# State-space mixer: channel-major partition layout for the scan operands with merged DRAM loads, plus a new mixing schedule and token order in the last projection chunk

A Trainium2 kernel in Tile, reviewed for correctness before it was run.

## The reference

~~~python
import math
import jax, jax.numpy as jnp
from jax import lax
import numpy as np
D_MODEL = 1024
BATCH = 1
SEQ = 512
DEPTH = 1
D_MIX = D_MODEL
D_SSM = D_MIX // 2
SSM_GROUP = 16
N_SSM_GROUPS = D_SSM // SSM_GROUP
SSM_STATE = 64
D_ATTN = D_MIX - D_SSM
HEAD_DIM = 64
N_HEADS = D_ATTN // HEAD_DIM
N_KV_HEADS = 2
KV_REP = N_HEADS // N_KV_HEADS
D_KV = N_KV_HEADS * HEAD_DIM
D_IN = D_SSM + D_ATTN + 2 * D_KV
WINDOW = 128
BLOCK = WINDOW
ROPE_THETA = 500000.0
ROPE_DIM = HEAD_DIM // 4
D_FF = ((8 * D_MODEL // 3 + 255) // 256) * 256
RES_HALF = 0.5
EPS = 1e-6
NEG_INF = -1e30
DT_MIN = 1e-3
DT_MAX = 1e-1
kernel_name = "hymba_s5_swa_sink_macaron"
F32 = jnp.float32
def rms_norm(x, g):
    xf = x.astype(F32)
    y = xf * lax.rsqrt(jnp.mean(xf * xf, axis=-1, keepdims=True) + EPS)
    return (y * g.astype(F32)).astype(x.dtype)
def swiglu(h, w_gate, w_up, w_down):
    return (jax.nn.silu(h @ w_gate) * (h @ w_up)) @ w_down
def rope_tables(L):
    half = ROPE_DIM // 2
    inv_freq = ROPE_THETA ** (-jnp.arange(half, dtype=F32) * 2.0 / ROPE_DIM)
    ang = jnp.arange(L, dtype=F32)[:, None] * inv_freq[None, :]
    return jnp.cos(ang), jnp.sin(ang)
def partial_rope(t, cos, sin):
    half = ROPE_DIM // 2
    c = cos[None, :, None, :]
    s = sin[None, :, None, :]
    t1 = t[..., :half].astype(F32)
    t2 = t[..., half:ROPE_DIM].astype(F32)
    rot = jnp.concatenate([t1 * c - t2 * s, t2 * c + t1 * s], axis=-1).astype(t.dtype)
    return jnp.concatenate([rot, t[..., ROPE_DIM:]], axis=-1)
def s5_mixer(u, A_re, A_im, log_dt, B_re, B_im, C_re, C_im, D, w_glu, b_glu):
    Bsz, L, _ = u.shape
    uf = u.astype(F32).reshape(Bsz, L, N_SSM_GROUPS, SSM_GROUP)
    lam = lax.complex(A_re.astype(F32), A_im.astype(F32))
    dt = jnp.exp(log_dt.astype(F32))[:, None]
    lam_bar = jnp.exp(lam * dt)
    zoh = (lam_bar - 1.0) / lam
    B_bar = zoh[..., None] * lax.complex(B_re.astype(F32), B_im.astype(F32))
    bu = lax.complex(jnp.einsum('blgc,gpc->blgp', uf, B_bar.real),
                     jnp.einsum('blgc,gpc->blgp', uf, B_bar.imag))
    a = jnp.broadcast_to(lam_bar, (1, L) + lam_bar.shape)
    def combine(left, right):
        a_l, b_l = left
        a_r, b_r = right
        return a_l * a_r, a_r * b_l + b_r
    _, states = lax.associative_scan(combine, (a, bu), axis=1)
    y = (jnp.einsum('blgp,gcp->blgc', states.real, C_re.astype(F32))
         - jnp.einsum('blgp,gcp->blgc', states.imag, C_im.astype(F32)))
    y = y + D.astype(F32).reshape(N_SSM_GROUPS, SSM_GROUP) * uf
    y = jax.nn.gelu(y.reshape(Bsz, L, D_SSM))
    y = y * jax.nn.sigmoid(y @ w_glu.astype(F32) + b_glu.astype(F32))
    return y.astype(u.dtype)
def swa_sink_attention(q, k, v, sinks):
    Bsz, L = q.shape[:2]
    nb = L // BLOCK
    qb = q.reshape(Bsz, nb, BLOCK, N_KV_HEADS, KV_REP, HEAD_DIM)
    def band(t):
        tb = t.reshape(Bsz, nb, BLOCK, N_KV_HEADS, HEAD_DIM)
        prev = jnp.pad(tb[:, :-1], ((0, 0), (1, 0), (0, 0), (0, 0), (0, 0)))
        return jnp.concatenate([prev, tb], axis=2)
    kw, vw = band(k), band(v)
    scale = 1.0 / math.sqrt(HEAD_DIM)
    scores = jnp.einsum('bnqkrd,bnskd->bnkrqs', qb, kw).astype(F32) * scale
    qi = jnp.arange(BLOCK)[:, None]
    sj = jnp.arange(2 * BLOCK)[None, :]
    diff = qi + BLOCK - sj
    in_band = (diff >= 0) & (diff < WINDOW)
    blk = jnp.arange(nb)[:, None, None]
    k_valid = (blk * BLOCK - BLOCK + sj[None]) >= 0
    mask = in_band[None] & k_valid
    scores = jnp.where(mask[None, :, None, None], scores, NEG_INF)
    sink = sinks.astype(F32).reshape(N_KV_HEADS, KV_REP)[None, None, :, :, None, None]
    sink = jnp.broadcast_to(sink, scores.shape[:-1] + (1,))
    probs = jax.nn.softmax(jnp.concatenate([scores, sink], axis=-1), axis=-1)[..., :-1]
    out = jnp.einsum('bnkrqs,bnskd->bnqkrd', probs.astype(v.dtype), vw)
    return out.reshape(Bsz, L, N_HEADS * HEAD_DIM)
def setup_inputs(seed: int = 0) -> dict:
    key = jax.random.key(seed)
    ks = jax.random.split(key, 32)
    nrm = lambda k, shape, s: jax.random.normal(k, shape, F32) * s
    gain = lambda k, n: 1.0 + 0.02 * jax.random.normal(k, (DEPTH, n), F32)
    P, G, C = SSM_STATE, N_SSM_GROUPS, SSM_GROUP
    a_im = math.pi * jnp.broadcast_to(jnp.arange(P, dtype=F32), (DEPTH, G, P))
    return {
        "x": jax.random.normal(ks[0], (BATCH, SEQ, D_MODEL), F32),
        "ffn1_norm": gain(ks[1], D_MODEL),
        "ffn1_w_gate": nrm(ks[2], (DEPTH, D_MODEL, D_FF), D_MODEL ** -0.5),
        "ffn1_w_up": nrm(ks[3], (DEPTH, D_MODEL, D_FF), D_MODEL ** -0.5),
        "ffn1_w_down": nrm(ks[4], (DEPTH, D_FF, D_MODEL), D_FF ** -0.5),
        "mix_norm": gain(ks[5], D_MODEL),
        "w_in": nrm(ks[6], (DEPTH, D_MODEL, D_IN), D_MODEL ** -0.5),
        "ssm_A_re": -0.5 + 0.01 * jax.random.normal(ks[7], (DEPTH, G, P), F32),
        "ssm_A_im": a_im + 0.01 * jax.random.normal(ks[8], (DEPTH, G, P), F32),
        "ssm_log_dt": jax.random.uniform(ks[9], (DEPTH, G), F32, math.log(DT_MIN), math.log(DT_MAX)),
        "ssm_B_re": nrm(ks[10], (DEPTH, G, P, C), (2 * C) ** -0.5),
        "ssm_B_im": nrm(ks[11], (DEPTH, G, P, C), (2 * C) ** -0.5),
        "ssm_C_re": nrm(ks[12], (DEPTH, G, C, P), (2 * P) ** -0.5),
        "ssm_C_im": nrm(ks[13], (DEPTH, G, C, P), (2 * P) ** -0.5),
        "ssm_D": nrm(ks[14], (DEPTH, D_SSM), 1.0),
        "ssm_w_glu": nrm(ks[15], (DEPTH, D_SSM, D_SSM), D_SSM ** -0.5),
        "ssm_b_glu": nrm(ks[16], (DEPTH, D_SSM), 0.01),
        "attn_sinks": nrm(ks[17], (DEPTH, N_HEADS), 1.0),
        "ssm_out_norm": gain(ks[18], D_SSM),
        "attn_out_norm": gain(ks[19], D_ATTN),
        "w_out": nrm(ks[20], (DEPTH, D_MIX, D_MODEL), D_MIX ** -0.5),
        "ffn2_norm": gain(ks[21], D_MODEL),
        "ffn2_w_gate": nrm(ks[22], (DEPTH, D_MODEL, D_FF), D_MODEL ** -0.5),
        "ffn2_w_up": nrm(ks[23], (DEPTH, D_MODEL, D_FF), D_MODEL ** -0.5),
        "ffn2_w_down": nrm(ks[24], (DEPTH, D_FF, D_MODEL), D_FF ** -0.5),
        "final_norm": 1.0 + 0.02 * jax.random.normal(ks[25], (D_MODEL,), F32),
    }
def reference(x, ffn1_norm, ffn1_w_gate, ffn1_w_up, ffn1_w_down, mix_norm, w_in,
              ssm_A_re, ssm_A_im, ssm_log_dt, ssm_B_re, ssm_B_im, ssm_C_re, ssm_C_im,
              ssm_D, ssm_w_glu, ssm_b_glu, attn_sinks, ssm_out_norm, attn_out_norm,
              w_out, ffn2_norm, ffn2_w_gate, ffn2_w_up, ffn2_w_down, final_norm):
    Bsz, L, _ = x.shape
    cos, sin = rope_tables(L)
    for l in range(DEPTH):
        h = rms_norm(x, ffn1_norm[l])
        x = x + RES_HALF * swiglu(h, ffn1_w_gate[l], ffn1_w_up[l], ffn1_w_down[l])
        h = rms_norm(x, mix_norm[l])
        proj = h @ w_in[l]
        u, q, k, v = jnp.split(proj, [D_SSM, D_SSM + D_ATTN, D_SSM + D_ATTN + D_KV], axis=-1)
        q = partial_rope(q.reshape(Bsz, L, N_HEADS, HEAD_DIM), cos, sin)
        k = partial_rope(k.reshape(Bsz, L, N_KV_HEADS, HEAD_DIM), cos, sin)
        v = v.reshape(Bsz, L, N_KV_HEADS, HEAD_DIM)
        y_ssm = s5_mixer(u, ssm_A_re[l], ssm_A_im[l], ssm_log_dt[l], ssm_B_re[l], ssm_B_im[l],
                         ssm_C_re[l], ssm_C_im[l], ssm_D[l], ssm_w_glu[l], ssm_b_glu[l])
        y_attn = swa_sink_attention(q, k, v, attn_sinks[l])
        y = jnp.concatenate([rms_norm(y_ssm, ssm_out_norm[l]),
                             rms_norm(y_attn, attn_out_norm[l])], axis=-1)
        x = x + y @ w_out[l]
        h = rms_norm(x, ffn2_norm[l])
        x = x + RES_HALF * swiglu(h, ffn2_w_gate[l], ffn2_w_up[l], ffn2_w_down[l])
    return rms_norm(x, final_norm)
_drawn_inputs = setup_inputs
def setup_inputs(seed=0):
    import zlib
    import numpy as np
    out = dict(_drawn_inputs(seed))
    spreads = {}
    factors = {'ffn1_norm': 5.176,
     'mix_norm': 2.697,
     'ssm_A_re': 200.0,
     'ssm_b_glu': 40.69,
     'attn_sinks': 16.979,
     'ssm_out_norm': 116.786,
     'attn_out_norm': 129.973,
     'ffn2_norm': 28.272,
     'final_norm': 22.257,
     'ssm_A_im': 36.776,
     'ssm_log_dt': 39.008,
     'ssm_B_re': 51.704,
     'ssm_B_im': 49.88,
     'ssm_C_re': 51.376,
     'ssm_C_im': 51.056}
    for name, (base, spread) in spreads.items():
        noise = np.random.default_rng([zlib.crc32(name.encode()), seed]).standard_normal(out[name].shape)
        drawn = base * np.exp(spread * noise) if base else spread * noise
        out[name] = __import__('jax').numpy.asarray(drawn.astype(out[name].dtype))
    for name, factor in factors.items():
        out[name] = (out[name] * factor).astype(out[name].dtype)
    return out
~~~

## The kernel before

This version passed the check below.

Parts that the change does not touch are left out, as marked.

~~~python
from contextlib import ExitStack
import numpy as np
import concourse.bacc as bacc
import concourse.bass as bass
import concourse.tile as tile
from concourse import mybir
from concourse.bass_utils import run_bass_kernel_spmd
F32 = mybir.dt.float32
F32R = mybir.dt.float32r
I32 = mybir.dt.int32
AF = mybir.ActivationFunctionType
ALU = mybir.AluOpType
AX = mybir.AxisListType
P = 128
D = 1024
L = 512
KT = D // P
DFF = 2816
NF = DFF // P
NG = 32
NP = NG // 2
SC = 16
T = 8
NCH = L // T
NH = 8
HD = 64
HALF = 8
EPS = 1e-6
FGROUPS = {1: ((0, 6), (6, 12), (12, 17), (17, 22)), 2: ((0, 6), (6, 12), (12, 18), (18, 22))}
HEADS = [0, 1, 4, 5, 2, 3, 6, 7]
TAIL_EARLY = 0
PR_AT = (0, 0, 1)
PRB_AT = (0, 1, 3)
NCL = 6
AHEAD = 2
WAHEAD = 2
GAP = 4
PREP = (0, 1, 1, 1, 0)
SCALED = -1.0 / 8192.0
RND = 12582912.0
ORDER = ("R0 U0 U1 R1 u0 u1 l0 U2 K0 P0 U3 u2 u3 K1 k0 l1 L0 C0 P1 t0 L1 C1 Y0 C2 Z0 C3 q0 q3 q2 q1 Q2 Y1 Q0 "
         "Q1 S4 S0 Q3 E4 S5 S1 S2 E0 E1 S3 E2 T0 Z1 E5 E3 S6 E6 T1 G0 G1 T2 T5 G2 V0 G3 N0 T3 S7 E7 T4 V1 T6 "
         "O0 D0 V2 T7 D1 D2 D3 V3 W0 M0 O1 W1 O2 W2 M1 O3 W3 X0 W4 N1 w2 W5 w0 X1 X2 X3 X4 W6 x0 w1 x1 w4 w3 "
         "w5 X5 X6 x2 w6 W7 x3 X7 x4 w7 x5 x6 x7")
ENGINES = ("higlu1=G hiout00=G loglu1=G loout00=G lowq3=G pt01=V pt11=V pt20=A pt21=V pt30=A pt31=V pt41=V "
           "pt51=V ql1=G ql3=G y001=A y011=A yh000=V yh100=V yh101=V yh111=V yl000=G yl010=G yl110=G zi0=V zi1=V "
           "zr0=V zr1=V ro00=V ro01=V ro02=V ro03=V ro10=V ro11=V ro12=V ro13=V")
PIO2 = [float.fromhex("0x1.92p+0"), float.fromhex("0x1.fb4p-12"), float.fromhex("0x1.4442d18469899p-24")]
def lay_out(inp):
    g = {n: np.asarray(a, dtype=a.dtype) for n, a in inp.items()}
    c = np.ascontiguousarray
    out = {}
    out["xT"] = c(g["x"].reshape(L, D).T.reshape(KT, P, L))
    def wtiles(w):
        k, m = w.shape
# ... lines 56 to 68 left out
    out["gfin"] = c(np.tile(g["final_norm"][None, :], (P, 1)))
# ... lines 70 to 79 left out
    out["gains"] = c(np.concatenate(
        [cols(g["ffn1_norm"][0]), cols(g["mix_norm"][0]), cols(g["ffn2_norm"][0]), cols(g["final_norm"]),
         cols(g["ssm_out_norm"][0]), cols(g["attn_out_norm"][0]), cols(g["ssm_b_glu"][0]),
         np.tile(g["attn_sinks"][0][HEADS][None, :], (P, 1))], axis=1))
    def dup(a):
        return np.tile(a.T, (2, 1))
    out["sprm"] = c(np.concatenate(
        [dup(g["ssm_A_re"][0]), dup(g["ssm_A_im"][0]), np.tile(g["ssm_log_dt"][0][None, :], (P, 1))], axis=1))
    def pairs(a):
        return a.reshape(NP, 2 * 64, SC).transpose(1, 0, 2).reshape(P, NP * SC)
    out["sB"] = c(np.concatenate([pairs(g["ssm_B_re"][0]), pairs(g["ssm_B_im"][0])], axis=1))
    cre = g["ssm_C_re"][0].transpose(2, 0, 1)
    cim = g["ssm_C_im"][0].transpose(2, 0, 1)
    out["sC"] = c(np.stack([np.concatenate([cre, cim]).reshape(P, 512),
                            np.concatenate([cim, cre]).reshape(P, 512)], axis=1))
    cbd = np.zeros((2, 2, 64, NP, 2, SC), np.float32)
    for g2 in range(2):
        cbd[0, g2, :, :, g2] = cre[:, g2::2]
        cbd[1, g2, :, :, g2] = cim[:, g2::2]
    out["sCbd"] = c(cbd.reshape(2, P, 512).transpose(1, 0, 2))
    dp = np.zeros((P, NG, SC), np.float32)
    dd = g["ssm_D"][0].reshape(NG, SC)
    for ch in range(SC):
        dp[112 + ch, :, ch] = dd[:, ch]
    out["sD"] = c(dp.reshape(P, 512))
    inv = np.float32(500000.0) ** (-np.arange(HALF, dtype=np.float32) * np.float32(2.0) / np.float32(16.0))
    ang = np.arange(L, dtype=np.float32)[:, None] * inv.astype(np.float32)[None, :]
    cs, sn = np.cos(ang.astype(np.float64)), np.sin(ang.astype(np.float64))
    tab = np.concatenate([cs, cs, -sn, sn], axis=1).astype(np.float32)
    tab = tab.reshape(4, P, 32).transpose(1, 0, 2).reshape(P, 128)
    q = np.arange(P)[:, None]
    s = np.arange(2 * P)[None, :]
    diff = q + P - s
    mask = np.where((diff >= 0) & (diff < P), 0.0, -1e30)
    sgn = np.where(np.arange(P) < 64, 1.0, -1.0)[:, None]
    out["cst"] = c(np.concatenate([np.eye(P), np.ones((P, P)), tab, mask, sgn], axis=1).astype(np.float32))
    return out
class Body:
    def __init__(self, ctx, tc, d, out):
# ... lines 119 to 122 left out
        self.cp = ctx.enter_context(tc.tile_pool(name="cp", bufs=1))
        self.wp = ctx.enter_context(tc.tile_pool(name="wp", bufs=3))
        self.tp = ctx.enter_context(tc.tile_pool(name="tp", bufs=2))
        self.m2p = ctx.enter_context(tc.tile_pool(name="m2p", bufs=43))
        self.pp = ctx.enter_context(tc.tile_pool(name="pp", bufs=8, space=bass.MemoryType.PSUM))
        self.dp = ctx.enter_context(tc.tile_pool(name="dp", bufs=1, space=bass.MemoryType.DRAM))
# ... lines 129 to 134 left out
    def m2(self, dt=F32, name="m2"):
        return self.m2p.tile([P, 512], dt, name=name, tag="m2")
    def ps(self, name="ps"):
        return self.pp.tile([P, 512], F32, name=name, tag="ps")
    def tiny(self, n, name, dt=F32):
        return self.tp.tile([P, n], dt, name=name)
    def weight_tiles(self):
        return (self.wp.tile([P, 1024], F32, name="wraw"), self.wp.tile([P, 1024], F32R, name="whi"),
                self.wp.tile([P, 1024], F32R, name="wlo"))
    def weight_part(self, tiles, src, c0, c1, key=""):
        raw, hi, lo = (t[:, c0:c1] for t in tiles)
        self.nc.sync.dma_start(raw, src[:, c0:c1])
        self.copy("hi" + key, hi, raw)
        self.eng("lo" + key).tensor_tensor(lo, raw, hi.bitcast(F32), op=ALU.subtract)
    def weight(self, src, cols, key=""):
        t = self.weight_tiles()
        self.weight_part(t, src, 0, cols, key)
        return t[1][:, :cols], t[2][:, :cols]
    def mm3(self, out, wh, wl, xh, xl, start, stop, **kw):
        mm = self.nc.tensor.matmul
        mm(out, wh, xh, start=start, stop=False, **kw)
        mm(out, wh, xl, start=False, stop=False, **kw)
        mm(out, wl, xh, start=False, stop=stop, **kw)
        if self.small:
            self.small.pop(0)()
# ... lines 160 to 176 left out
    def rsqrt(self, v, n):
# ... lines 178 to 180 left out
        for i in range(3):
# ... lines 182 to 185 left out
            z = self.tiny(n, "rs_y") if i < 2 else self.tp.tile([P, n], F32, name="rs_o", bufs=4)
# ... lines 187 to 189 left out
    def rstd_tok(self, pieces, dim, done):
        nc = self.nc
        pr = self.ps("pr")
        def mm(tt, i):
            nc.tensor.matmul(pr[:, tt:tt + 1], pieces[i][:, tt * P:(tt + 1) * P], self.ones[:, 0:1],
                             start=(i == 0), stop=(i == len(pieces) - 1))
        def last():
# ... lines 197 to 203 left out
    def rstd_bcast(self, rtok):
# ... lines 205 to 209 left out
        for n, r in enumerate((hi, lo)):
            dg = self.m2(F32R, "dg")
            nc.vector.tensor_tensor(dg.rearrange("p (t q) -> p t q", t=4),
                                    self.ident.rearrange("p (o q) -> p o q", o=1).broadcast_to([P, 4, P]),
                                    r.bitcast(F32).rearrange("p (t o) -> p t o", o=1).broadcast_to([P, 4, P]),
                                    op=ALU.mult)
            nc.tensor.matmul(pr, self.ones_r, dg, start=(n == 0), stop=(n == 1))
        r = self.m2(name="R")
        nc.scalar.copy(r, pr)
        return r
    class SumSq:
        def __init__(self, b):
            self.b, self.acc, self.n = b, None, 0
            self.pieces = []
        def add(self, x, last=False, eng=None):
            b = self.b
            sq = b.m2(name="sq")
# ... lines 227 to 233 left out
    def consts(self):
        nc = self.nc
        self.cst = self.cp.tile([P, 641], F32, name="cst")
        self.gains = self.cp.tile([P, 52], F32, name="gains")
        nc.scalar.dma_start(self.gains, self.d["gains"])
        self.ident = self.cst[:, 0:128]
        self.ones = self.cst[:, 128:256]
        self.rope = self.cst[:, 256:384].rearrange("p (t c) -> p t c", t=4)
# ... lines 242 to 247 left out
    def start(self):
        nc = self.nc
        self.prenorm(self.g_ffn1)
        self.x = [self.cp.tile([P, 512], F32, name=f"x{k}") for k in range(KT)]
        src = self.d["wgu1"][0]
        ws = [self.weight_tiles() for _ in range(2)]
        cuts = {0: (0, 2), 2: (2, 5), 5: (5, 8)}
        for k in range(KT):
            nc.sync.dma_start(self.x[k], self.d["xT"][k])
            if k in cuts:
                for gu in range(2):
                    self.weight_part(ws[gu], src[gu].rearrange("p k m -> p (k m)"), cuts[k][0] * P, cuts[k][1] * P)
            self.xg.append(self.split_gain(self.x[k], self.g_ffn1[:, k:k + 1]))
        self.first = [(w[1], w[2]) for w in ws]
    def first_norm(self):
        self.nc.sync.dma_start(self.cst, self.d["cst"])
        self.ones_r = self.cp.tile([P, P], F32R, name="ones_r")
        self.nc.vector.tensor_copy(self.ones_r, self.ones)
        for k in range(KT):
            self.ss.add(self.x[k], last=(k == KT - 1), eng=self.nc.vector)
        self.norm_tok()
    def warm_up(self):
# ... lines 270 to 274 left out
        for _ in range(8):
            nc.tensor.matmul(ps, z[:, 0:P], z, start=True, stop=True)
    def prenorm(self, g):
        self.xg = []
# ... lines 279 to 290 left out
    def activate(self, pg, pu):
# ... lines 292 to 300 left out
        return self.split(a)
    def first_pair(self, i, wgu, xg):
        if i == 1:
            ws = self.first
# ... lines 305 to 377 left out
    def quarters(self):
        nc, cp = self.nc, self.cp
        V, A, G = nc.vector, nc.scalar, nc.gpsimd
# ... lines 381 to 390 left out
        big = cp.tile([P, 4, 1024], F32R, name="xq", tag="big")
        half = [cp.tile([P, 2, 1024], F32R, name="xh", tag="half", bufs=2) for _ in range(2)]
        homes = [b[:, i] for b in (big, *half) for i in range(b.shape[1])]
        homes += [cp.tile([P, 1024], F32R, name="xr", tag="rce", bufs=3) for _ in range(3)]
        homes += [cp.tile([P, 1024], F32R, name="xu", tag="u4", bufs=2) for _ in range(2)]
        homes += [cp.tile([P, 1024], F32R, name="xx")]
# ... lines 397 to 427 left out
    def pair_weights(self, j, gu):
        nc = self.nc
        src = self.d["wgs2"][j, gu]
        raw = self.wp.tile([P, 1024], F32, name="wraw")
# ... lines 432 to 447 left out
    def pairs(self, js):
        nc = self.nc
        V, A = nc.vector, nc.scalar
# ... lines 451 to 455 left out
        def prepare(i):
# ... lines 457 to 461 left out
            hi, lo = parts[i] = [self.wp.tile([P, 1024], F32R, name=x) for x in ("whi", "wlo")]
# ... lines 463 to 515 left out
    def ffn2(self):
        xg, wgu, wd = self.xg, self.d["wgu2"], self.d["wd2"]
        prep, acts, pend = [], [], []
        for gi, (f0, f1) in enumerate(FGROUPS[2]):
            acts = []
            f = f0
            while f < f1:
# ... lines 523 to 525 left out
                if f == 0:
                    pend.append(self.first_pair(2, wgu, xg))
                else:
                    got = []
                    for gu in range(2):
                        wh, wl = self.weight(wgu[f, gu].rearrange("p k m -> p (k m)"), 1024)
                        ps = self.ps("gu")
                        for k in range(KT):
                            self.mm3(ps, wh[:, k * P:(k + 1) * P], wl[:, k * P:(k + 1) * P], xg[k][0], xg[k][1],
                                     k == 0, k == KT - 1)
                        got.append(ps)
                        if (f, gu) == (1, 0):
# ... lines 538 to 549 left out
    def prep_steps(self):
        nc, cp, tp, d = self.nc, self.cp, self.tp, self.d
        V, G = nc.vector, nc.gpsimd
# ... lines 553 to 556 left out
        S = self
# ... lines 558 to 587 left out
        def exp(out, x):
# ... lines 589 to 601 left out
            tt(k2, k, k1, ALU.subtract)
            for kk in (k1, k2):
                b = t32("2k1" if kk is k1 else "2k2")
                ts(b.bitcast(I32), kk, 127.0, ALU.add, 8388608.0, ALU.mult)
                o = out if kk is k2 else t32("e1")
                tt(o, e, b, ALU.mult)
                e = o
        prm = cp.tile([P, 3 * NG], F32, name="s_prm")
        are, aim, ldt = (prm[:, i * NG:(i + 1) * NG] for i in range(3))
        ar, ai, er, cs_, sn_, zr, zi = (cp.tile([P, NG], F32, name=f"s_{n}")
                                        for n in ("ar", "ai", "er", "c", "s", "zr", "zi"))
        @step
        def _():
            nc.sync.dma_start(prm, d["sprm"])
            dt = t32("dt")
            exp(dt, ldt)
# ... lines 618 to 623 left out
        def _():
            phi = S.phi
            c1, c2, c3 = PIO2
            K, tmp, k, r = t32("K"), t32("tmp"), t32("kk"), t32("rr")
            rint(K, phi, 1.0 / (4096 * 1.5707963267948966))
            p1 = t32("p1")
# ... lines 630 to 677 left out
        pr = {n: cp.tile([P, NP], F32, name=f"p_{n}") for n in ("ar", "ai", "er", "c", "s", "zr", "zi")}
        @step
        def _():
            for n, src in (("ar", ar), ("ai", ai), ("er", er), ("c", cs_), ("s", sn_), ("zr", zr), ("zi", zi)):
                v = src.rearrange("p (q g) -> p q g", g=2)
                for g2 in range(2):
                    V.tensor_copy(pr[n][g2 * 64:g2 * 64 + 64], v[g2 * 64:g2 * 64 + 64, :, g2])
        def big(name):
            return cp.tile([P, 4096], F32, name=name, tag="big")
        def half_tile(name):
            return cp.tile([P, 2048], F32, name=name, tag="half", bufs=2)
        S.half_tile = half_tile
        aB = big("aB").rearrange("p (r q s c) -> p r q s c", r=2, q=NP, s=T)
        def bc(v, n):
            k = v.shape[1]
            return v.rearrange("p (q o) -> p q o", o=1).broadcast_to([P, k, n])
        def half(t, i):
            return t[:, i * 256:(i + 1) * 256].rearrange("p (q c) -> p q c", q=NP)
        @step
        def _():
            sb = S.m2(name="sB")
            nc.sync.dma_start(sb, d["sB"])
            bre, bim = half(sb, 0), half(sb, 1)
            zrb, zib = bc(pr["zr"], SC), bc(pr["zi"], SC)
            t = S.m2(name="tB")
            t2 = S.m2(name="tB2")
            tt(half(t, 0), bre, zrb, ALU.mult, G)
            tt(half(t, 1), bim, zib, ALU.mult, G)
            tt(aB[:, 0, :, 7], half(t, 0), half(t, 1), ALU.subtract, G)
            tt(half(t2, 0), bim, zrb, ALU.mult, G)
            tt(half(t2, 1), bre, zib, ALU.mult, G)
            tt(aB[:, 1, :, 7], half(t2, 0), half(t2, 1), ALU.add, G)
        def chain_b(s):
            def f():
                arb, aib = bc(pr["ar"], SC), bc(pr["ai"], SC)
                x, y = aB[:, 0, :, s + 1], aB[:, 1, :, s + 1]
                t = S.m2(name="tB")
                t2 = S.m2(name="tB2")
                tt(half(t, 0), x, arb, ALU.mult, G)
                tt(half(t, 1), y, aib, ALU.mult, G)
                tt(aB[:, 0, :, s], half(t, 0), half(t, 1), ALU.subtract, G)
                tt(half(t2, 0), y, arb, ALU.mult, G)
                tt(half(t2, 1), x, aib, ALU.mult, G)
                tt(aB[:, 1, :, s], half(t2, 0), half(t2, 1), ALU.add, G)
            return f
        for s in range(T - 2, -1, -1):
            steps.append(chain_b(s))
        S.matV = [half_tile("matV").rearrange("p (r x) -> p r x", r=2) for _ in range(2)]
        def matv(r, q4):
            def f():
                ps = S.ps("tV")
                for i in range(4):
                    q = q4 * 4 + i
                    nc.tensor.transpose(ps[:, i * P:(i + 1) * P], aB[:, r, q].rearrange("p s c -> p (s c)"), S.ident)
                (nc.scalar.copy if q4 % 2 else V.tensor_copy)(S.matV[q4 // 2][:, r, q4 % 2 * 512:(q4 % 2 + 1) * 512], ps)
            return f
        steps += [lambda: None] * GAP
        for r in range(2):
            for q4 in range(4):
                steps.append(matv(r, q4))
        dz = S.dp.tile([2, SC, 15, NG // 2, SC], F32, name="dz")
        st = {}
        @step
        def _():
            cr, ci, nci = S.m2(name="cbr"), S.m2(name="cbi"), S.m2(name="ncbi")
            dd = S.m2(name="sD")
            nc.sync.dma_start(cr, d["sCbd"][:, 0])
            nc.sync.dma_start(ci, d["sCbd"][:, 1])
            nc.sync.dma_start(dd, d["sD"])
            ts(nci, ci, -1.0, ALU.mult)
            st["ps"] = S.ps("qp")
            st["dd"] = dd
            def mm(q, r, c):
                nc.tensor.matmul(st["ps"][:, q * 32:(q + 1) * 32], aB[:, r, q].rearrange("p s c -> p (s c)"),
                                 c[:, q * 32:(q + 1) * 32], start=(r == 0), stop=(r == 1))
            for q in range(NP):
                for r, c in ((0, cr), (1, nci)):
                    S.small.append(lambda q=q, r=r, c=c: mm(q, r, c))
            S.small.append(toep)
        def toep():
            ps, dd = st["ps"], st["dd"]
            qs = S.m2(name="qs")
            tt(qs, ps, dd, ALU.add)
            z = S.m2(name="zero")
            V.memset(z, 0.0)
            for h in range(2):
                nc.sync.dma_start(dz[h, :, T:].rearrange("c b g e -> c b (g e)"),
                                  z[0:SC, 0:256].rearrange("p (o x) -> p o x", o=1).broadcast_to([SC, T - 1, 256]))
            for s in range(T):
                nc.sync.dma_start(dz[:, :, s].rearrange("h c g e -> c h (g e)"),
                                  qs[s * SC:(s + 1) * SC].rearrange("p (h x) -> p h x", h=2))
        S.dz = dz
        S.rho, S.ec, S.es = (cp.tile([P, NP, NCH], F32, name=n, tag="rce", bufs=3) for n in ("rho", "ec", "es"))
        def square(c, s):
            c2, s2, cs2 = (self.tiny(NP, f"q_{n}") for n in ("c2", "s2", "cs"))
            tt(c2, c, c, ALU.mult)
            tt(s2, s, s, ALU.mult)
            tt(cs2, c, s, ALU.mult)
            cn, sn = self.tiny(NP, "q_cn"), self.tiny(NP, "q_sn")
            tt(cn, c2, s2, ALU.subtract)
            ts(sn, cs2, 2.0, ALU.mult)
            a, b, f = self.tiny(NP, "q_a"), self.tiny(NP, "q_b"), self.tiny(NP, "q_f")
            tt(a, cn, cn, ALU.mult)
            tt(b, sn, sn, ALU.mult)
            m = self.tiny(NP, "q_m")
            tt(m, a, b, ALU.add)
            ts(f, m, -0.5, ALU.mult, 1.5, ALU.add)
            co, so = self.tiny(NP, "q_co"), self.tiny(NP, "q_so")
            tt(co, cn, f, ALU.mult)
            tt(so, sn, f, ALU.mult)
            return co, so
        @step
        def _():
            e2, e4, e8 = (self.tiny(NP, f"e{n}") for n in (2, 4, 8))
            tt(e2, pr["er"], pr["er"], ALU.mult)
            tt(e4, e2, e2, ALU.mult)
# ... lines 794 to 797 left out
            for _ in range(3):
                c, s = square(c, s)
            st["c"], st["s"] = c, s
            G.memset(S.ec[:, :, 0:1], 1.0)
            G.memset(S.es[:, :, 0:1], 0.0)
        def double(n):
            def f():
                c, s = st["c"], st["s"]
                cb, sb = bc(c, n), bc(s, n)
                e, i = S.ec[:, :, 0:n], S.es[:, :, 0:n]
                v = [S.m2(name=f"tE{j}")[:, :NP * n].rearrange("p (q n) -> p q n", q=NP) for j in range(4)]
                tt(v[0], e, cb, ALU.mult, G)
                tt(v[1], i, sb, ALU.mult, G)
# ... lines 811 to 814 left out
                if 2 * n < NCH:
                    st["c"], st["s"] = square(c, s)
            return f
        n = 1
# ... lines 819 to 822 left out
        def _():
            S.drain()
            S.matC = big("matC").rearrange("p (g s c) -> p g s c", g=NG, s=T)
            pq = [S.m2(name="sC") for _ in range(2)]
            for i in range(2):
                nc.sync.dma_start(pq[i], d["sC"][:, i])
            x0, y0 = S.m2(name="X0"), S.m2(name="Y")
            ts(x0, pq[0], S.sgn, ALU.mult)
            ts(y0, pq[1], -1.0, ALU.mult)
            st["x"] = x0.rearrange("p (g c) -> p g c", c=SC)
            st["y"] = y0.rearrange("p (g c) -> p g c", c=SC)
        def chain_c(j):
            def f():
                arb, aib = bc(ar, SC), bc(ai, SC)
                x, y = st["x"], st["y"]
                xn = S.matC[:, :, T - j]
                t = [S.m2(name=f"tC{i}").rearrange("p (g c) -> p g c", c=SC) for i in range(2)]
                tt(t[0], x, arb, ALU.mult, G)
                tt(t[1], y, aib, ALU.mult, G)
                tt(xn, t[0], t[1], ALU.add, G)
                if j < T:
                    t = [S.m2(name=f"tC{i}").rearrange("p (g c) -> p g c", c=SC) for i in range(2)]
                    yn = S.m2(name="Y").rearrange("p (g c) -> p g c", c=SC)
                    tt(t[0], y, arb, ALU.mult, G)
                    tt(t[1], x, aib, ALU.mult, G)
                    tt(yn, t[0], t[1], ALU.subtract, G)
                    st["y"] = yn
                st["x"] = xn
            return f
        for j in range(1, T + 1):
            steps.append(chain_c(j))
        return steps
    def load_matT(self, h):
        t = self.half_tile("matT")
        self.matT[h] = t.rearrange("p (s g c) -> p s g c", s=T, g=NG // 2)
        zv = self.dz[h].rearrange("c b g e -> c (b g e)")
        for j in range(T):
            self.nc.sync.dma_start(t[j * SC:(j + 1) * SC], zv[:, j * 256:(j + T) * 256])
    def mixing(self):
        nc, d = self.nc, self.d
        V, A, G, PE = nc.vector, nc.scalar, nc.gpsimd, nc.tensor
        xg = self.xg
        self.du = self.dp.tile([512, 512], F32, name="du")
        self.U, self.matT = {}, {}
        self.S = {}
        pu, pq, qs, ks, hold = {}, [], {}, {}, {}
        self.v = self.m2(name="v").rearrange("p (t c) -> p t c", t=4)
        self.kH = [self.m2(F32R, "kH") for _ in range(2)]
        self.kL = [self.m2(F32R, "kL") for _ in range(2)]
        for kv in range(2):
# ... lines 873 to 881 left out
        names = {"U": lambda m: (f"u{m}", d["wu"][m]), "K": lambda c: (f"wkv{c}", d["wkv"][c]),
                 "C": lambda c: (f"wq{c}", d["wq"][c]), "G": lambda m: (f"glu{m // 2}", d["wglu"][m // 2]),
                 "W": lambda m: (f"out0{m // 2}", d["wout"][0, m // 2]),
                 "X": lambda m: (f"out1{m // 2}", d["wout"][1, m // 2])}
        srcs = dict(names[step[0]](int(step[1])) for step in ORDER.split() if step[0] in names)
        need, got = list(srcs), {}
        def fetch(key):
            at = list(srcs).index(key)
            while need and list(srcs).index(need[0]) < at + WAHEAD:
                n = need.pop(0)
                got[n] = self.weight(srcs[n].rearrange("p k m -> p (k m)"), 1024, n)
            return got.pop(key)
        self.fetch = fetch
        def u_mm(m):
            wh, wl = fetch(f"u{m}")
            pu[m] = self.ps("pu")
            for k in range(KT):
                self.mm3(pu[m], wh[:, k * P:(k + 1) * P], wl[:, k * P:(k + 1) * P], xg[k][0], xg[k][1],
                         k == 0, k == KT - 1)
        def norm(i):
            (self.norm_bcast if i else self.norm_tok)()
        def tok_mm(wname, c, n, nk):
            key = (wname, c)
            if c == 0:
                hold[wname] = [self.ps("pt") for _ in range(4)]
            wh, wl = fetch(f"{wname}{c}")
            for kk in range(nk):
                k = c * nk + kk
                for t in range(4):
                    xs = [xg[k][i][:, t * P:(t + 1) * P] for i in range(2)]
                    wsl = slice(kk * n, (kk + 1) * n)
                    o = hold[wname][t][:, 0:n]
                    PE.matmul(o, xs[0], wh[:, wsl], start=(k == 0), stop=False)
                    PE.matmul(o, xs[0], wl[:, wsl], start=False, stop=False)
                    PE.matmul(o, xs[1], wh[:, wsl], start=False, stop=(k == KT - 1))
        def k_out(_):
            for t in range(4):
                r = self.rtok[:, t:t + 1]
                ps = hold["wkv"][t]
                kt = self.tp.tile([P, 2, HD], F32, name="kt", bufs=4)
                A.activation(kt.rearrange("p h e -> p (h e)"), ps[:, 0:P], AF.Copy, scale=r)
                if self.eng(f"v{t}", "A") is A:
                    A.activation(self.v[:, t], ps[:, P:2 * P], AF.Copy, scale=r)
                else:
                    V.tensor_scalar(self.v[:, t], ps[:, P:2 * P], r, None, op0=ALU.mult)
                self.apply_rope(kt, t, 2)
                ks[t] = kt
        def k_t(_):
            ps = self.ps("tk")
            for t in range(4):
                PE.transpose(ps[:, t * P:(t + 1) * P], ks[t].rearrange("p h e -> p (h e)"), self.ident)
            for kv in range(2):
                rows, other = (slice(r * 64, r * 64 + 64) for r in (kv, 1 - kv))
                hi = self.kH[kv].bitcast(F32)
                A.copy(self.kH[kv][rows], ps[rows])
                A.copy(self.kH[kv][other], ps[rows])
                V.tensor_tensor(self.kL[kv][rows], ps[rows], hi[rows], op=ALU.subtract)
        def q_out(t):
            if "rq" not in hold:
                hold["rq"] = self.tiny(4, "rq")
                V.tensor_scalar(hold["rq"], self.rtok, 0.125, None, op0=ALU.mult)
            q = self.m2(name="q").rearrange("p (h e) -> p h e", h=NH)
            A.activation(q.rearrange("p h e -> p (h e)"), hold["wq"][t], AF.Copy, scale=hold["rq"][:, t:t + 1])
            self.apply_rope(q, t, NH)
            qs[t] = q
        def q_t(t):
            ps = self.ps("tq")
            for j in range(4):
                PE.transpose(ps[:, j * P:(j + 1) * P], qs[t][:, 2 * j:2 * j + 2].rearrange("p h e -> p (h e)"),
                             self.ident)
            self.qT[t] = [self.m2(F32R, "qT") for _ in range(2)]
            e, src = self.eng(f"ql{t}"), ps
            if e is G:
                src = self.m2(name="qraw")
                A.copy(src, ps)
            for kv, qT in enumerate(self.qT[t]):
                rows, other = (slice(r * 64, r * 64 + 64) for r in (kv, 1 - kv))
                A.copy(qT[rows], ps[rows])
                e.tensor_tensor(qT[other], src[rows], qT[rows].bitcast(F32), op=ALU.subtract)
        wt, po = {}, {}
        def out_half(half, m):
# ... lines 963 to 967 left out
            for k in range(4):
                c = ((m % 2) * 4 + k) * P
                src = (self.s2, self.attn)[half][k]
                self.mm3(ps, w[0][:, c:c + P], w[1][:, c:c + P], src[0], src[1], k == 0, k == 3)
        def ssm_add(m):
            t = self.m2(name="ot")
# ... lines 974 to 982 left out
        run = {"U": u_mm, "R": norm, "u": lambda m: self.u_out(m, pu[m]), "l": self.u_load,
               "K": lambda c: tok_mm("wkv", c, 256, 4), "C": lambda c: tok_mm("wq", c, 512, 2),
               "k": k_out, "t": k_t, "q": q_out, "P": self.ssm_state, "L": self.load_matT, "Q": q_t, "S": self.scores, "E": self.softmax, "T": self.probs_t, "V": self.values, "O": self.attn_out,
               "Y": self.ssm_out, "Z": self.ssm_out_t, "G": self.glu, "N": self.ssm_rstd, "D": self.ssm_split,
               "M": self.attn_rstd, "W": lambda m: out_half(0, m), "X": lambda m: out_half(1, m), "w": ssm_add,
               "x": attn_add}
        for step in ORDER.split():
            run[step[0]](int(step[1]))
    def u_out(self, m, ps):
        u = self.m2(name="u")
        self.nc.vector.tensor_tensor(u.rearrange("p (s n) -> p s n", s=T), ps.rearrange("p (n s) -> p s n", s=T),
                                     self.R.rearrange("p (n s) -> p s n", s=T), op=ALU.mult)
        self.nc.sync.dma_start(self.du[m * P:(m + 1) * P], u)
    def u_load(self, h):
        duv = self.du.rearrange("(g c) (s n) -> s c g n", c=SC, s=T)
        U = self.cp.tile([P, 16, NCH], F32, name="U", tag="u4", bufs=2)
        for s in range(T):
            self.nc.sync.dma_start(U[s * SC:(s + 1) * SC], duv[s][:, h * 16:(h + 1) * 16])
        self.U[h] = U
    def apply_rope(self, t, tt, nh):
        V = self.eng(f"rope{nh}{tt}")
        cc = self.rope[:, tt, 0:16].rearrange("p (o e) -> p o e", o=1).broadcast_to([P, nh, 16])
        sn = self.rope[:, tt, 16:32].rearrange("p (o e) -> p o e", o=1)
        a = self.tp.tile([P, nh, 16], F32, name="ra")
        b = self.tp.tile([P, nh, 16], F32, name="rb")
        V.tensor_tensor(a, t[:, :, 0:16], cc, op=ALU.mult)
        V.tensor_tensor(b[:, :, 0:8], t[:, :, 8:16], sn[:, :, 0:8].broadcast_to([P, nh, 8]), op=ALU.mult)
        V.tensor_tensor(b[:, :, 8:16], t[:, :, 0:8], sn[:, :, 8:16].broadcast_to([P, nh, 8]), op=ALU.mult)
        V.tensor_tensor(t[:, :, 0:16], a, b, op=ALU.add)
    def ssm_state(self, h):
        nc = self.nc
        V, G, PE = nc.vector, nc.gpsimd, nc.tensor
        U = self.U[h]
        pv = [self.ps("pv") for _ in range(2)]
        for r in range(2):
            for qq in range(8):
                for g2 in range(2):
                    PE.matmul(pv[r][g2 * 64:(g2 + 1) * 64, qq * 64:(qq + 1) * 64],
                              self.matV[h][:, r, qq * P + g2 * 64:qq * P + g2 * 64 + 64],
                              U[:, 2 * qq + g2], start=True, stop=True)
# ... lines 1023 to 1039 left out
        for i in range(2):
            st = self.m2(name="S").rearrange("p (g n) -> p g n", g=8)
            self.S[h].append(st)
            G.memset(st[:, :, 0:1], 0.0)
            sv = st.rearrange("p (q g) n -> p q g n", g=2)
            qs = slice(4 * i, 4 * i + 4)
            for g2 in range(2):
                ip = slice(g2 * 64, g2 * 64 + 64)
                for c, op in enumerate((ALU.subtract, ALU.add)):
                    self.eng(f"s{h}{i}{g2}{c}").tensor_tensor(sv[c * 64:c * 64 + 64, :, g2, 1:], tv[2 * c][ip, qs, :-1],
                                                              tv[2 * c + 1][ip, qs, :-1], op=op)
    def ssm_out(self, h):
        nc = self.nc
        A, V, PE = nc.scalar, nc.vector, nc.tensor
        U = self.U[h]
        yg = self.cp.tile([P, T, 8, SC], F32, name="yg", tag="u4", bufs=2)
        for i in range(2):
            ps = self.ps("py")
            for g4 in range(4):
                for m2 in range(2):
                    gg = m2 * 8 + i * 4 + g4
                    g = h * 16 + gg
                    o = ps[m2 * 64:(m2 + 1) * 64, g4 * P:(g4 + 1) * P]
                    PE.matmul(o, U[:, gg], self.matT[h][:, :, gg], start=True, stop=False)
                    PE.matmul(o, self.S[h][m2][:, gg - m2 * 8], self.matC[:, g].rearrange("p s c -> p (s c)"),
                              start=False, stop=True)
            A.activation(yg[:, :, i * 4:(i + 1) * 4].rearrange("p s g c -> p g s c"),
                         ps.rearrange("p (g s c) -> p g s c", g=4, s=T), AF.Gelu_apprx_tanh)
        self.yg = getattr(self, "yg", {})
        self.yg[h] = yg
    def ssm_out_t(self, h):
        nc = self.nc
        A, V, PE = nc.scalar, nc.vector, nc.tensor
# ... lines 1073 to 1076 left out
        for j in range(2):
            ps = self.ps("ty")
            for s4 in range(4):
                s = j * 4 + s4
                PE.transpose(ps[:, s4 * P:(s4 + 1) * P], yg[:, T - 1 - s].rearrange("p g c -> p (g c)"), self.ident)
            pv = ps.rearrange("p (s m n) -> p s m n", s=4, m=2)
            for m2 in range(2):
# ... lines 1084 to 1120 left out
    def scores(self, i):
        b, half = divmod(i, 2)
        nc = self.nc
        V, PE = nc.vector, nc.tensor
        W = P if b == 0 else 2 * P
        k0 = max(b - 1, 0) * P
        mask = self.mask[:, 2 * P - W:]
        tiny = lambda n: self.tp.tile([P, 4], F32, name=n, bufs=6)
        mx = tiny("mx")
        sc = []
        for pr in range(2):
            ps = self.ps("sc")
            for j in range(2):
# ... lines 1134 to 1136 left out
                o = ps[:, j * 256:(j + 1) * 256]
                PE.matmul(o, q, self.kH[kv][:, k0:k0 + 256], start=True, stop=False)
                PE.matmul(o, q, self.kL[kv][:, k0:k0 + 256], start=False, stop=True)
            s = self.m2(name="s")
            for j in range(2):
# ... lines 1142 to 1151 left out
    def softmax(self, i):
        b, half = divmod(i, 2)
        nc = self.nc
        V, A = nc.vector, nc.scalar
        W = P if b == 0 else 2 * P
        sc, ng, ds = self.sc[i]
        tiny = lambda n: self.tp.tile([P, 4], F32, name=n, bufs=6)
# ... lines 1159 to 1169 left out
        if half == 0:
            self.rec[b] = self.tp.tile([P, NH], F32, name="rec", bufs=4)
        V.reciprocal(self.rec[b][:, half * 4:half * 4 + 4], den)
        self.probs[i] = prs
    def probs_t(self, i):
# ... lines 1175 to 1177 left out
        W = nk * P
# ... lines 1179 to 1189 left out
    def values(self, b):
        nc = self.nc
        V, A, PE = nc.vector, nc.scalar, nc.tensor
# ... lines 1193 to 1220 left out
    def tail_weights(self, half):
# ... lines 1222 to 1226 left out
        for j in range(0, nf, 2):
            raws.append(self.wp.tile([P, 2, 512], F32, name="wraw"))
            nc.sync.dma_start(raws[-1], wd[j:j + 2, :, cs].rearrange("j p c -> p j c"))
        if half == 0:
            self.tail_w = [[None, None] for _ in range(nf)], [[None, None] for _ in range(nf)]
            b = self.cp.tile([P, 2, 2, 2, 512], F32R, name="tailw", tag="big")
            homes = [[b[:, n, i] for n in range(2)] for i in range(nf // 2)]
        else:
            homes = [[self.wp.tile([P, 2, 512], F32R, name=n) for n in ("whi", "wlo")] for _ in raws]
# ... lines 1236 to 1243 left out
    def tail(self, f0, acts):
# ... lines 1245 to 1247 left out
        gb = self.cp.tile([P, D], F32, name="gb", tag="u4", bufs=2)
# ... lines 1249 to 1362 left out
def kernel(**inputs):
    arrs = lay_out(inputs)
    nc = bacc.Bacc("TRN2", target_bir_lowering=False, num_devices=1)
    d = {n: nc.dram_tensor(n, a.shape, F32, kind="ExternalInput").ap() for n, a in arrs.items()}
    out = [nc.dram_tensor("out0", (KT, P, 256), F32, kind="ExternalOutput").ap(),
           nc.dram_tensor("out1", (2, P, D), F32, kind="ExternalOutput").ap()]
# ... lines 1369 to 1380 left out
~~~

## The change

The partition index of the state-space operands changes from (step, channel) to (channel, step), so that step and channel of the `du` scratch tensor merge into one stride. Each half of `U` and each Toeplitz matrix `matT` can then be loaded with one 128-partition DMA instead of eight small ones, and the Toeplitz blocks are written to DRAM with one DMA per half. The mixing order is rearranged around these earlier loads. The last chunk of each token-major projection finishes one token tile at a time, so its consumers can start sooner.

~~~diff
--- before.py
+++ after.py
@@ -34,13 +34,14 @@
 NCL = 6
 AHEAD = 2
 WAHEAD = 2
 GAP = 4
+TOKENS = (0, 2, 1, 3)
 PREP = (0, 1, 1, 1, 0)
 SCALED = -1.0 / 8192.0
 RND = 12582912.0
-ORDER = ("R0 U0 U1 R1 u0 u1 l0 U2 K0 P0 U3 u2 u3 K1 k0 l1 L0 C0 P1 t0 L1 C1 Y0 C2 Z0 C3 q0 q3 q2 q1 Q2 Y1 Q0 "
-         "Q1 S4 S0 Q3 E4 S5 S1 S2 E0 E1 S3 E2 T0 Z1 E5 E3 S6 E6 T1 G0 G1 T2 T5 G2 V0 G3 N0 T3 S7 E7 T4 V1 T6 "
+ORDER = ("R0 U0 U1 R1 u0 u1 l0 U2 U3 u2 u3 l1 K0 P0 K1 L0 k0 P1 C0 L1 t0 C1 Y0 C2 C3 q0 q2 Q0 q1 Q2 q3 Y1 S0 "
+         "S4 Q1 Q3 S1 S5 Z0 E4 S2 E0 E1 S3 E2 T0 Z1 E5 E3 S6 E6 T1 G0 G1 T2 T5 G2 V0 G3 N0 T3 S7 E7 T4 V1 T6 "
          "O0 D0 V2 T7 D1 D2 D3 V3 W0 M0 O1 W1 O2 W2 M1 O3 W3 X0 W4 N1 w2 W5 w0 X1 X2 X3 X4 W6 x0 w1 x1 w4 w3 "
          "w5 X5 X6 x2 w6 W7 x3 X7 x4 w7 x5 x6 x7")
 ENGINES = ("higlu1=G hiout00=G loglu1=G loout00=G lowq3=G pt01=V pt11=V pt20=A pt21=V pt30=A pt31=V pt41=V "
            "pt51=V ql1=G ql3=G y001=A y011=A yh000=V yh100=V yh101=V yh111=V yl000=G yl010=G yl110=G zi0=V zi1=V "
@@ -99,9 +100,9 @@
     out["sCbd"] = c(cbd.reshape(2, P, 512).transpose(1, 0, 2))
     dp = np.zeros((P, NG, SC), np.float32)
     dd = g["ssm_D"][0].reshape(NG, SC)
     for ch in range(SC):
-        dp[112 + ch, :, ch] = dd[:, ch]
+        dp[ch * T + T - 1, :, ch] = dd[:, ch]
     out["sD"] = c(dp.reshape(P, 512))
     inv = np.float32(500000.0) ** (-np.arange(HALF, dtype=np.float32) * np.float32(2.0) / np.float32(16.0))
     ang = np.arange(L, dtype=np.float32)[:, None] * inv.astype(np.float32)[None, :]
     cs, sn = np.cos(ang.astype(np.float64)), np.sin(ang.astype(np.float64))
@@ -686,9 +687,9 @@
             return cp.tile([P, 4096], F32, name=name, tag="big")
         def half_tile(name):
             return cp.tile([P, 2048], F32, name=name, tag="half", bufs=2)
         S.half_tile = half_tile
-        aB = big("aB").rearrange("p (r q s c) -> p r q s c", r=2, q=NP, s=T)
+        aB = big("aB").rearrange("p (r q c s) -> p r q s c", r=2, q=NP, s=T)
         def bc(v, n):
             k = v.shape[1]
             return v.rearrange("p (q o) -> p q o", o=1).broadcast_to([P, k, n])
         def half(t, i):
@@ -727,9 +728,9 @@
             def f():
                 ps = S.ps("tV")
                 for i in range(4):
                     q = q4 * 4 + i
-                    nc.tensor.transpose(ps[:, i * P:(i + 1) * P], aB[:, r, q].rearrange("p s c -> p (s c)"), S.ident)
+                    nc.tensor.transpose(ps[:, i * P:(i + 1) * P], aB[:, r, q].rearrange("p s c -> p c s").rearrange("p c s -> p (c s)"), S.ident)
                 (nc.scalar.copy if q4 % 2 else V.tensor_copy)(S.matV[q4 // 2][:, r, q4 % 2 * 512:(q4 % 2 + 1) * 512], ps)
             return f
         steps += [lambda: None] * GAP
         for r in range(2):
@@ -747,9 +748,9 @@
             ts(nci, ci, -1.0, ALU.mult)
             st["ps"] = S.ps("qp")
             st["dd"] = dd
             def mm(q, r, c):
-                nc.tensor.matmul(st["ps"][:, q * 32:(q + 1) * 32], aB[:, r, q].rearrange("p s c -> p (s c)"),
+                nc.tensor.matmul(st["ps"][:, q * 32:(q + 1) * 32], aB[:, r, q].rearrange("p s c -> p c s").rearrange("p c s -> p (c s)"),
                                  c[:, q * 32:(q + 1) * 32], start=(r == 0), stop=(r == 1))
             for q in range(NP):
                 for r, c in ((0, cr), (1, nci)):
                     S.small.append(lambda q=q, r=r, c=c: mm(q, r, c))
@@ -762,11 +763,10 @@
             V.memset(z, 0.0)
             for h in range(2):
                 nc.sync.dma_start(dz[h, :, T:].rearrange("c b g e -> c b (g e)"),
                                   z[0:SC, 0:256].rearrange("p (o x) -> p o x", o=1).broadcast_to([SC, T - 1, 256]))
-            for s in range(T):
-                nc.sync.dma_start(dz[:, :, s].rearrange("h c g e -> c h (g e)"),
-                                  qs[s * SC:(s + 1) * SC].rearrange("p (h x) -> p h x", h=2))
+            for h in range(2):
+                nc.sync.dma_start(dz[h, :, 0:T].rearrange("c b g e -> c b (g e)"), qs[:, h * 256:(h + 1) * 256])
         S.dz = dz
         S.rho, S.ec, S.es = (cp.tile([P, NP, NCH], F32, name=n, tag="rce", bufs=3) for n in ("rho", "ec", "es"))
         def square(c, s):
             c2, s2, cs2 = (self.tiny(NP, f"q_{n}") for n in ("c2", "s2", "cs"))
@@ -855,10 +855,10 @@
     def load_matT(self, h):
         t = self.half_tile("matT")
         self.matT[h] = t.rearrange("p (s g c) -> p s g c", s=T, g=NG // 2)
         zv = self.dz[h].rearrange("c b g e -> c (b g e)")
-        for j in range(T):
-            self.nc.sync.dma_start(t[j * SC:(j + 1) * SC], zv[:, j * 256:(j + T) * 256])
+        src = bass.AP(zv.tensor, zv.offset, [list(zv.ap[0]), [256, T], [1, T * 256]])
+        self.nc.sync.dma_start(t, src)
     def mixing(self):
         nc, d = self.nc, self.d
         V, A, G, PE = nc.vector, nc.scalar, nc.gpsimd, nc.tensor
         xg = self.xg
@@ -904,17 +904,19 @@
             key = (wname, c)
             if c == 0:
                 hold[wname] = [self.ps("pt") for _ in range(4)]
             wh, wl = fetch(f"{wname}{c}")
-            for kk in range(nk):
+            turns = [(kk, t) for kk in range(nk) for t in range(4)]
+            if (c + 1) * nk == KT:
+                turns = [(kk, t) for t in TOKENS for kk in range(nk)]
+            for kk, t in turns:
                 k = c * nk + kk
-                for t in range(4):
-                    xs = [xg[k][i][:, t * P:(t + 1) * P] for i in range(2)]
-                    wsl = slice(kk * n, (kk + 1) * n)
-                    o = hold[wname][t][:, 0:n]
-                    PE.matmul(o, xs[0], wh[:, wsl], start=(k == 0), stop=False)
-                    PE.matmul(o, xs[0], wl[:, wsl], start=False, stop=False)
-                    PE.matmul(o, xs[1], wh[:, wsl], start=False, stop=(k == KT - 1))
+                xs = [xg[k][i][:, t * P:(t + 1) * P] for i in range(2)]
+                wsl = slice(kk * n, (kk + 1) * n)
+                o = hold[wname][t][:, 0:n]
+                PE.matmul(o, xs[0], wh[:, wsl], start=(k == 0), stop=False)
+                PE.matmul(o, xs[0], wl[:, wsl], start=False, stop=False)
+                PE.matmul(o, xs[1], wh[:, wsl], start=False, stop=(k == KT - 1))
         def k_out(_):
             for t in range(4):
                 r = self.rtok[:, t:t + 1]
                 ps = hold["wkv"][t]
@@ -993,12 +995,11 @@
         self.nc.vector.tensor_tensor(u.rearrange("p (s n) -> p s n", s=T), ps.rearrange("p (n s) -> p s n", s=T),
                                      self.R.rearrange("p (n s) -> p s n", s=T), op=ALU.mult)
         self.nc.sync.dma_start(self.du[m * P:(m + 1) * P], u)
     def u_load(self, h):
-        duv = self.du.rearrange("(g c) (s n) -> s c g n", c=SC, s=T)
+        duv = self.du.rearrange("(g c) (s n) -> (c s) g n", c=SC, s=T)
         U = self.cp.tile([P, 16, NCH], F32, name="U", tag="u4", bufs=2)
-        for s in range(T):
-            self.nc.sync.dma_start(U[s * SC:(s + 1) * SC], duv[s][:, h * 16:(h + 1) * 16])
+        self.nc.sync.dma_start(U, duv[:, h * 16:(h + 1) * 16])
         self.U[h] = U
     def apply_rope(self, t, tt, nh):
         V = self.eng(f"rope{nh}{tt}")
         cc = self.rope[:, tt, 0:16].rearrange("p (o e) -> p o e", o=1).broadcast_to([P, nh, 16])
~~~

## The check

The check is the build for the chip, then a run in the instruction-level simulator with its race detector on. The run must end, and the outputs must be finite and agree with the reference within bounds. The ways it can end:

A. it passes
B. a data race: two accesses to the same memory (SBUF, PSUM or DRAM) that nothing orders, a PSUM bank conflict among them
C. a semaphore race: a wait that different increments can meet, or an increment or clear that is not ordered with a wait and can change what the wait sees
D. deadlock or hang: instructions wait on each other for ever, whether the build finds the cycle, the simulator stops, or the run times out
E. NaN or inf turns up in an output or on the way
F. wrong values: finite, but they differ from the reference by more than the check allows
G. a read of memory that was never written or still holds another tile's data, or an access out of bounds
H. the build refuses the kernel: no space, an operand or instruction that the hardware rules do not allow, or a check of the builder such as low-precision accumulation
I. the chip stops the program with an error

## The review, before the run

**Layout agreement.** Four operands must share the new partition index c*8+s.
- `U`: in `du`, channel has step 512 over 16 and s has step 64 over 8. Since 8*64 = 512, `(c s)` merges to step 64, count 128. Both sides of the load are [128, 16, 64].
- `aB`: `"p (r q c s) -> p r q s c"` leaves c = 4096/(2*16*8) = 16. Every use by s index (`aB[:, 0, :, 7]`, `chain_b`) still sees [p, q, c], now with c step 8.
- The transpose and the `qp` matmul reorder to c, s with steps 8 and 1. That merges to 128 contiguous elements, so `matV` rows and `qs` rows are (c s).
- `sD`: the zero-lag row was 7*16+ch and is now `ch * T + T - 1`, at most 127. It matches `qs` at s = 7.

**Toeplitz path.** `dz[h, :, 0:T]` iterates c, b, then 256 values, and `qs[:, h*256:(h+1)*256]` iterates c*8+b, then 256 values, so the order is the same. Columns h*256 onward are groups 16h onward.

The old rows were `zv[:, j*256:(j+T)*256]`. The new pattern is [3840,16], [256,8], [1,2048], so row c*8+j reads `zv[c, 256*j + x]`. The last element is 15*3840 + 7*256 + 2047 = 61439, inside the 61440 of one half. All of it is written, b 0..7 from `qs` and b 8..14 from `z`. The column order (s g c) is unchanged, so `ssm_out` and the reversed `yg[:, T-1-s]` still hold.

**DMA shapes.** This deserves the least trust. Two DMAs pair a [128, N] SBUF operand with a [16, 8, N] DRAM operand: the `dz` store and `dma_start(t, src)`. Element counts agree (32768 and 262144). Every old call shown had equal shapes, so a shape test in the builder would refuse these.

The Trainium skill (DMA: Bandwidth & Descriptors) forbids stepping partitions in a later SBUF dimension and advises blocking on the DRAM side, which is what this does. It also describes DMAs whose two sides split their dims differently. The SBUF side stays one partition dimension plus one contiguous run. It would break if the builder split that partition dimension to match the DRAM side.

**Ordering.** `src` is built from `zv.tensor` and `zv.offset`, so accesses should still be recorded against `dz`. If that link were lost, the load would race the `dz` stores. `l0` reads du elements 0..131071 and `u2` starts at 131072. `l1` now follows `u2 u3` directly, and both `du` writes precede it in the code.

**Slots.**
- `half` (2): `L0` follows `P0` and `L1` follows `P1`, so each `matT` finds a released `matV`.
- `u4` (2): the order is U0, U1, yg0, yg1. yg0's first write waits for U0, whose last readers are the i=1 matmuls of `Y0`; those need only another PSUM bank. With `Z0` moved after `Y1`, yg1 takes U1's slot in the same way. No cycle.
- PSUM (8): `K0` 4 plus `P0` 2 makes 6. `k0` frees four before `C0`. `C0` 4, `t0` 1 and `Y0` 2 make 7.
- `m2` (43): at `Y0`, about 16 for `xg`, 5 for k/v and 4 for S, plus temporaries. By `Z0`, `xg` is gone; 5 k/v, 8 qT, 8 score tiles and a handful from `Z0` fit.
- Score tinies have 6 buffers; at `S2` four score steps are still open, since `E4` came first.

**Order dependencies.** The token set is unchanged. Each `q` precedes its `Q`, each `Q` and `t0` precede their `S`, and each `S` precedes its `E`. `srcs` is derived from `ORDER`, so the fetch order follows, still one ahead in three buffers.

**`tok_mm`.** `(c + 1) * nk == KT` holds for wkv at c=1 (nk=4) and wq at c=3 (nk=2). Each token has its own bank, k still ascends per token, start occurs at k=0 and stop at k=7. No group is cleared by another.

**Numerics.** Rows of a contraction are permuted consistently, which changes rounding only. No new dtype or function appears.

Chances: A 72%, B 5%, C 1%, D 4%, E 1%, F 4%, G 2%, H 10%, I 1%.

Forecast: A

## The result

The version passed the check. It also gave the right result on a Trainium2 chip.

## Which parts matter

Each of these was run through the same check:

- the change without its part at lines 766 to 860 (from `for s in range(T):`) of the kernel before: gave wrong values ("output 0 (1, 512, 1024): relative error 9.717e-01 (under 2e-2 is asked for); farthest at (0, 176, 177): 97.80596160888672 for -9.789559364318848")
- the change without its part at lines 908 to 1000 (from `for kk in range(nk):`) of the kernel before: gave wrong values ("output 0 (1, 512, 1024): relative error 9.951e-01 (under 2e-2 is asked for); farthest at (0, 216, 563): -76.03433990478516 for 28.843475341796875")

## Why

The version passed, and the explanation rests mainly on index algebra. Five places must agree on partition index c*8+s: the `U` load, `aB`, the `sD` row, the `dz` store and the `matT` load.

**`U`.** `"(g c) (s n) -> (c s) g n"` merges because the channel step of `du` is 512 and 8 steps of 64 are also 512. The DMA therefore sees one partition dimension of step 64 and count 128.

The run without the part at lines 908 to 1000 restores the eight loads of the form `U[s * SC:(s + 1) * SC]` and gave wrong values. There, row s*16+c meets `matV` and `matT` rows in c*8+s order. The two indices agree only where 15s = 7c, that is at rows 0 and 127, so 126 of 128 rows are mismatched. The same run also restores the old `tok_mm` loop, so it does not test the token order separately.

**Toeplitz blocks.** The new store sends `qs` row c*8+s to `dz[c, s]`. The load pattern `[list(zv.ap[0]), [256, T], [1, T * 256]]` puts `dz[c, j+b]` in row c*8+j, block b. For j+b above 7 it reads the zeros written from `z`.

The run without the part at lines 766 to 860 restores both old loops and gave wrong values. With them, row r of block b holds `qs[r + 16*b]` where that row exists, while the new rows need `qs[r + b]` within a channel. Only block 0 agrees, so seven of the eight output steps in a chunk get a wrong Toeplitz term. Store and load were restored together, so restoring only one of them was not run.

**Offset and bounds.** `zv.offset` carries the half. Dropping it would make the second `matT` a copy of the first (not run). The last element read is 61439 of 61440. Overlapping rows are harmless because only the source repeats.

**`sD`.** `dp[ch * T + T - 1, :, ch]` puts the direct term at lag zero of each channel. The old row, 112+ch, would fall on channels 14 and 15 only (not run).

**Ordering.** The load is built by hand, but on `zv.tensor`, the same DRAM tile. The run with the race detector on was clean and the values were right, which fits the `dz` stores being ordered before the load. The `du` writes precede `l1` in the code: `u2 u3 l1`.

**`tok_mm`.** In the last chunk, `TOKENS` is the outer loop and kk the inner. Each token has its own `pt` tile, and k still ascends 0 to 7 within it. The condition holds at c=1 for wkv and c=3 for wq. A list missing a token would leave that tile without its final terms (not run).

**Slots.** `L0` comes after `P0` and `L1` after `P1`, so the two `half` slots of `matV` can pass to `matT`. With `Z0` moved after `Y1`, both `yg` tiles are live at once in the two `u4` slots, each taking over a `U` slot after that half's last read. The build and run finished, so no cycle exists.

The evidence does not isolate `ORDER`, `TOKENS`, the `sD` row or the `aB` layout, and it shows no timings.

## On a chip

A simulator pass alone leaves open how the chip's DMA engines split a [128, N] SBUF side against a [16, 8, N] DRAM side. Whether the dependent `dz` and `du` loads are ordered after the writes is something the race detector does look at, since the check counts unordered DRAM accesses as races. The Trainium skill's page "DMA: Bandwidth & Descriptors" says queue order alone does not order such DMAs, and advises doing partition blocking with separate DMAs or on the DRAM side; the new code does the latter. The reported Trainium2 run gave the right result, which shows that the split came out right in that run; one right run does not by itself prove the ordering.

## The review in hindsight

The forecast was right. The deciding step was to trace one partition index, c*8+s, through `du`, `aB`, `sD`, the `dz` store and the `matT` load, with the strides and last element worked out. The two runs with a part left out confirm the coupling for the `U` load and for the `dz` store with the `matT` load; neither isolates `sD` or `aB`.

The place given the least trust, the unequal DMA shapes, was closed only as far as element counts and a skill page allowed. Nothing in the printed code accepted such a pair before, so 10% for H was fair.

One real softness: the bank count starts at `K0` and leaves out the `qp` tile and the `pu` tiles, and the `m2` count ends in "a handful". Those two suspicions were estimated rather than closed.

## What to carry to other kernels

When a contraction's partition order changes, list every operand that carries that index and compute its row formula: loads, stores to scratch DRAM, small correction tables and transposes. The two runs here show that leaving one group in the old order gives finite, wrong values with no error. For a DMA that merges several, check that the strides really merge, that the last element lies inside the tensor, and that any partition blocking is done on the DRAM side or with separate DMAs, as the DMA skill page advises.
